# A change to a kernel

A Trainium2 kernel in Tile. Each change is traced through the code before it is run; then its result is given, and at the end why.

## The inputs

From the reference program:

~~~python
D_MODEL = 1024
BATCH = 1
SEQ = 256
DEPTH = 1
N_MEM = 256
NORM_EPS = 1e-6
NEG_INF = -1e30
MIX_WIDTH = D_MODEL
MOBA_WIDTH = MIX_WIDTH // 2
RET_WIDTH = MIX_WIDTH - MOBA_WIDTH
MOBA_HEAD_DIM = 64
MOBA_HEADS = MOBA_WIDTH // MOBA_HEAD_DIM
MOBA_BLOCK = 256
MOBA_TOPK = 3
MOBA_Q_BLOCK = 32
ROPE_THETA = 500000.0
ROPE_DIM = MOBA_HEAD_DIM // 4
RET_HEADS = 4
RET_V_DIM = RET_WIDTH // RET_HEADS
RET_QK_DIM = RET_V_DIM // 2
RET_CHUNK = 128
RET_THETA = 10000.0
CROSS_HEADS = 4
CROSS_HEAD_DIM = D_MODEL // CROSS_HEADS
D_FF = -(-8 * D_MODEL // (3 * 256)) * 256
W_MQ = MOBA_WIDTH
W_MK = MOBA_WIDTH
W_MV = MOBA_WIDTH
W_RQ = RET_HEADS * RET_QK_DIM
W_RK = RET_HEADS * RET_QK_DIM
W_RV = RET_WIDTH
W_RG = RET_WIDTH
IN_PROJ_WIDTH = W_MQ + W_MK + W_MV + W_RQ + W_RK + W_RV + W_RG
DEPTH_2 = 2
Q_BLOCK = 128
D_FF_2 = 4 * D_MODEL
N_EVEN = (DEPTH_2 + 1) // 2
N_ODD = DEPTH_2 // 2
A_HEADS = 8
A_HEAD_DIM = 64
A_WIDTH = A_HEADS * A_HEAD_DIM
A_ROT_DIM = A_HEAD_DIM // 4
def setup_inputs(seed=0):
    out = dict(first_inputs(seed))
    for name, value in second_inputs(seed + 1).items():
        if name != "x":
            out[name + "_2"] = value
    return out
def setup_inputs(seed=0):
    import zlib
    import numpy as np
    out = dict(_drawn_inputs(seed))
    spreads = {}
    factors = {'norm_mix_pre_2': 2.751,
     'norm_mix_post_2': 4.777,
     'norm_ffn_pre_2': 4.437,
     'norm_ffn_post_2': 4.962,
     'odd_q_norm_2': 8.0,
     'odd_kv_norm_2': 6.608}
    for name, (base, spread) in spreads.items():
        noise = np.random.default_rng([zlib.crc32(name.encode()), seed]).standard_normal(out[name].shape)
        drawn = base * np.exp(spread * noise) if base else spread * noise
        out[name] = __import__('jax').numpy.asarray(drawn.astype(out[name].dtype))
    for name, factor in factors.items():
        out[name] = (out[name] * factor).astype(out[name].dtype)
    return out
~~~

## The kernel

This version passes the check below. Parts that the changes do not touch are left out, as marked.

~~~python
import math
from contextlib import ExitStack
import numpy as np
import concourse.bass as bass
import concourse.tile as tile
from concourse import mybir
F32 = mybir.dt.float32
F32R = mybir.dt.float32r
BF = mybir.dt.bfloat16
I32 = mybir.dt.int32
AF = mybir.ActivationFunctionType
ALU = mybir.AluOpType
AX = mybir.AxisListType
PSUM = bass.MemoryType.PSUM
P = 128
S = 256
NB = S // P
DM = 1024
EPS = 1e-6
NEG = -1e30
GONE = -3e38
THETA = 500000.0
F_SWI = 2816
F_MLP = 4096
CHAIN = 6
_C = {}
# ... lines 27 to 31 left out
N_CONST = _n
def constants():
    c = np.zeros((P, N_CONST), np.float32)
    def put(name, a):
        lo, hi = _C[name]
        c[:, lo:hi] = np.asarray(a, np.float32).reshape(-1, hi - lo)
# ... lines 38 to 49 left out
    def tables(inv):
        ang = (pos[:, None] * inv[None, :].astype(f)).astype(f)
        cc, ss = np.cos(ang), np.sin(ang)
        cc = np.concatenate([cc, cc], 1).reshape(NB, P, -1).transpose(1, 0, 2)
        ss = np.concatenate([-ss, ss], 1).reshape(NB, P, -1).transpose(1, 0, 2)
        return cc.reshape(P, -1), ss.reshape(P, -1)
# ... lines 56 to 64 left out
def _cols(*spans):
    return np.concatenate([np.arange(a, b) for a, b in spans])
def _wide(kts, widths, nk=2):
    out, c = [], 0
    for w in widths:
        out += [(k, min(nk, kts - k), c, c + w) for k in range(0, kts, nk)]
        c += w
    return out
def _down(kts, per_group, nk=2):
    return [(k, nk, c, c + 512) for g in range(0, kts, per_group) for c in (0, 512)
            for k in range(g, g + per_group, nk)]
_W5 = [512] * 8
WEIGHTS = {
# ... lines 78 to 99 left out
PRE = {
# ... lines 101 to 104 left out
COLS = {}
# ... lines 106 to 110 left out
N_COLS = _n
GAINS = {
# ... lines 113 to 116 left out
def pack(w, cols, blocks):
    if cols is not None:
        w = w[:, cols]
    parts = []
    for k, nk, a, b in blocks:
        t = w[k * P:(k + nk) * P, a:b].reshape(nk, P, b - a).transpose(1, 0, 2)
        parts.append(t.ravel())
    return np.ascontiguousarray(np.concatenate(parts))
class Group:
    def __init__(self, kern, name, n, pool=None, bufs=None):
        self.kern, self.name, self.n, self.pool, self.bufs = kern, name, n, pool, bufs
        self.got = []
    def __getitem__(self, i):
        while len(self.got) <= i:
            self.got.append(self.kern.wblock(self.name, self.pool, self.bufs))
        return self.got[i]
class Later:
    def __init__(self):
        self.hi = self.lo = self.r = None
class Kern:
    def __init__(self, tc, ins, out, ctx, debug=None):
        self.tc, self.nc, self.ins, self.out, self.ctx = tc, tc.nc, ins, out, ctx
        self.debug = debug
        pool = lambda n, b, **k: ctx.enter_context(tc.tile_pool(name=n, bufs=b, **k))
# ... lines 141 to 151 left out
        self.due = []
    def after(self, n, fn):
        d = [n, fn]
        self.due.append(d)
        return d
    def tick(self):
        for d in self.due:
            d[0] -= 1
        while True:
            ready = [d for d in self.due if d[0] <= 0]
            if not ready:
                return
            self.due.remove(ready[0])
            ready[0][1]()
    def flush(self):
        while self.due:
            self.due.pop(0)[1]()
    def need(self, handles):
        for d in handles:
            if any(d is x for x in self.due):
                self.due = [x for x in self.due if x is not d]
                d[1]()
    @staticmethod
    def take(gen, n=1):
        for _ in range(n):
            if next(gen, gen) is gen:
                return False
        return True
    @staticmethod
    def run_all(gen):
        for _ in gen:
            pass
    def wblock(self, name, pool=None, bufs=None):
        nc = self.nc
        k, nk, a, b = WEIGHTS[name][3][self.widx[name]]
# ... lines 187 to 190 left out
        src = self.ins["W_" + name]
        raw = self.wraw.tile([P, nk * n], F32, name="wraw", tag="wraw")
        nc.sync.dma_start(raw, bass.AP(tensor=src.tensor, offset=src.offset + off, ap=[[nk * n, P], [1, nk * n]]))
        pool = pool or self.whl
        hi = pool.tile([P, nk * n], F32R, name="whi", tag="whi", bufs=bufs)
        lo = pool.tile([P, nk * n], F32R, name="wlo", tag="wlo", bufs=bufs)
# ... lines 197 to 200 left out
    def gain(self, name, n=DM):
        inp, layer = GAINS[name]
        g = self.ins[inp]
        t = self.gpool.tile([P, n], F32, name="gain", tag="gain")
        self.nc.sync.dma_start(t, bass.AP(tensor=g.tensor, offset=g.offset + layer * n, ap=[[0, P], [1, n]]))
        return t
    def col(self, name):
        a, b = COLS[name]
        return self.gcols[:, a:b]
    def c(self, name):
        a, b = _C[name]
        return self.consts[:, a:b]
    def st(self, n=1):
        return self.small.tile([P, n], F32, name="st", tag=f"st{n}", bufs=16 if n == 1 else 6)
    def rsqrt(self, ms, n=1):
        r = self.st(n)
        self.nc.gpsimd.tensor_tensor(r, ms, self.mhalf[:, :n], op=ALU.pow)
        return r
    def times(self, r, by):
        t = self.st()
        self.nc.vector.tensor_scalar(t, r, by, None, op0=ALU.mult)
        return t
    def mean_sq(self, parts, n, scale=None):
        nc = self.nc
        sums = []
        sc = float(n) ** -0.5
        if scale is not None:
            sc = self.times(scale, sc)
        for x in parts:
            junk = self.scr.tile([P, 512], BF, name="junk", tag="junk", bufs=2)
            s = self.st()
            nc.scalar.activation(junk[:, :x.shape[1]], x, AF.Square, scale=sc, accum_out=s)
            sums.append(s)
        e = self.st()
        if len(sums) == 2:
            nc.vector.scalar_tensor_tensor(e, sums[0], EPS, sums[1], op0=ALU.add, op1=ALU.add)
        else:
            nc.vector.tensor_scalar(e, sums[0], EPS, None, op0=ALU.add)
        return self.rsqrt(e)
    def tp(self):
        return self.psum.tile([P, 4, P], F32, name="tp", tag="tp", bufs=2)
    def split(self, hi, lo, src, a, m, g=None):
        nc = self.nc
        tp = self.tp()
        for j in range(m):
            nc.tensor.transpose(tp[:, j, :], src(j), self.ident)
        s = slice(a, a + m)
        t = tp[:, :m, :]
        if g is not None:
            t = self.scr.tile([P, 4, P], F32, name="xg", tag="xg", bufs=4)[:, :m, :]
            nc.vector.tensor_mul(t, tp[:, :m, :], g[:, :, None].to_broadcast([P, m, P]))
        nc.scalar.activation(hi[:, s, :], t, AF.Copy)
        nc.vector.tensor_sub(lo[:, s, :], t, hi[:, s, :].bitcast(F32))
    def parts(self, n, name="h", pool=None, bufs=2):
        h = Later()
        pool = pool or self.act
        h.hi = pool.tile([P, n, P], F32R, name=name + "hi", tag=name + "hi", bufs=bufs)
        h.lo = pool.tile([P, n, P], F32R, name=name + "lo", tag=name + "lo", bufs=bufs)
        h.wait = []
        return h
    def split_later(self, h, delay, src, a, m, g=None):
        h.wait.append(self.after(delay, lambda: self.split(h.hi, h.lo, src, a, m, g)))
    def pre(self, x, g, delay=0, pool=None, name="h"):
        h = self.parts(8, name, pool)
        for i in range(2):
            self.split_later(h, delay + i, lambda j, i=i: x[:, (4 * i + j) * P:(4 * i + j + 1) * P], 4 * i, 4, g[:, 4 * i:4 * i + 4])
        h.r = self.mean_sq([x[:, :512], x[:, 512:]], DM)
        return h
    def mm3(self, ps, pairs, start=True, stop=True):
        nc = self.nc
        n = len(pairs)
        for i, (ah, al, bh, bl) in enumerate(pairs):
            nc.tensor.matmul(ps, ah, bh, start=start and i == 0, stop=False)
            nc.tensor.matmul(ps, ah, bl, start=False, stop=False)
            nc.tensor.matmul(ps, al, bh, start=False, stop=stop and i == n - 1)
    @staticmethod
    def pairs(h, block, base=0):
        k, nk, hi, lo = block
        return [(h.hi[:, k - base + j, :], h.lo[:, k - base + j, :], hi[:, j, :], lo[:, j, :]) for j in range(nk)]
    def proj(self, h, grp, done, tag="mm"):
        ps = None
        for i in range(grp.n):
            b = grp[i]
            if ps is None:
                self.need(h.wait)
                w = b[2].shape[2]
                ps = self.psum.tile([P, 512], F32, name=tag, tag=tag, bufs={"mm": 2, "acc": 4}[tag])[:, :w]
            pairs = self.pairs(h, b)
            for n, p in enumerate(pairs):
                last = i == grp.n - 1 and n == len(pairs) - 1
                self.mm3(ps, [p], start=i == 0 and n == 0, stop=last)
                if last:
                    done(ps)
                self.tick()
                yield
    def both(self, h, name, n, done):
        grp = Group(self, name, n)
        for b in range(NB):
            yield from self.proj(h[b], grp, lambda ps, b=b: done(b, ps))
    def scaled(self, out, ps, r):
        self.nc.scalar.activation(out, ps, AF.Copy, scale=r)
    def rope(self, t, heads, off, rd, cc, ss):
        nc = self.nc
        hf = rd // 2
        v = t[:, :, off:off + rd]
        ta = self.ph.tile([P, 512], F32, name="ra", tag="ra", bufs=1)[:, :heads * rd].rearrange("p (h d) -> p h d", h=heads)
        tb = self.ph.tile([P, 512], F32, name="rb", tag="rb", bufs=1)[:, :heads * rd].rearrange("p (h d) -> p h d", h=heads)
        bc = lambda a, w: a[:, None, :].to_broadcast([P, heads, w])
        nc.vector.tensor_mul(ta, v, bc(cc, rd))
        nc.vector.tensor_mul(tb[:, :, :hf], v[:, :, hf:], bc(ss[:, :hf], hf))
        nc.vector.tensor_mul(tb[:, :, hf:], v[:, :, :hf], bc(ss[:, hf:], hf))
        nc.vector.tensor_add(v, ta, tb)
    def copy(self, eng, out, src):
        if eng == "s":
            self.nc.scalar.activation(out, src, AF.Copy)
        else:
            self.nc.vector.tensor_copy(out, src)
    def trans(self, out, src, n, eng="s"):
        tp = self.tp()
        w = src(0).shape[1]
        for j in range(n):
            self.nc.tensor.transpose(tp[:w, j, :], src(j), self.ident)
        self.copy(eng, out, tp[:w, :n, :])
    def post(self, b, halves, g):
        nc = self.nc
        mg = []
        for i, ps in enumerate(halves):
            t = self.scr.tile([P, 512], F32, name="xg", tag="xg", bufs=4)
            nc.vector.tensor_mul(t, ps, g[:, 512 * i:512 * (i + 1)])
            mg.append(t)
        r = self.mean_sq(halves, DM)
        for i in range(2):
            s = slice(512 * i, 512 * (i + 1))
            nc.vector.scalar_tensor_tensor(self.x[b][:, s], mg[i], r, self.x[b][:, s], op0=ALU.mult, op1=ALU.add)
    def close(self, b, halves, g_post, g_next, nxt):
        self.post(b, halves, g_post)
        self.dbg(b)
        if g_next is None:
            o = self.out
            for i in range(2):
                self.nc.sync.dma_start(bass.AP(tensor=o.tensor, offset=o.offset + b * P * DM + 512 * i, ap=[[DM, P], [1, 512]]),
                                       self.x[b][:, 512 * i:512 * i + 512])
        else:
            nxt[b] = self.pre(self.x[b], g_next, CHAIN)
    def dbg(self, b):
        if self.debug is not None:
            d, i = self.debug
            i[b] += 1
            self.nc.sync.dma_start(d[i[b] - 1, b * P:(b + 1) * P, :], self.x[b])
    def out_proj(self, name, hT, g_post, g_next, nxt):
        grps = [Group(self, name, 4) for _ in range(2)]
        def one(b):
            ps = []
            for i in range(2):
                yield from self.proj(hT[b], grps[i], ps.append, "acc")
            self.close(b, ps, g_post, g_next, nxt)
        return [one(b) for b in range(NB)]
    @staticmethod
    def units(n_heads, nk, rows):
        per = 512 // nk
        step = 2 if rows else 1
        return [[h0 + i + step * j for j in range(per)] for h0 in range(0, n_heads, per * step) for i in range(step)]
    def attend(self, jobs):
        nc = self.nc
        n = len(jobs)
        live = {}
        def scores(u):
            j = jobs[u]
            nk, heads = j["nk"], j["heads"]
            nu, per, scale = 512 // nk, 512 // j["dv"], j.get("scale", 1.0)
            sp = self.psum.tile([P, nu, nk], F32, name="s", tag="acc", bufs=4)
            pr = self.ph.tile([P, nu, nk], F32, name="pr", tag="pr", bufs=3)
            mx = self.st(nu)
            for i, h in enumerate(heads):
                qs, ks = j["q"](h), j["k"](h)
                for p in range(len(qs)):
                    nc.tensor.matmul(sp[:, i, :], qs[p], ks[p], start=p == 0, stop=p == len(qs) - 1)
            if j["bias"] is None:
                nc.vector.tensor_reduce(mx, sp, op=ALU.max, axis=AX.X, negate=True)
                if scale != 1.0:
                    nc.vector.tensor_scalar(mx, mx, scale, None, op0=ALU.mult)
            rs = j["sums"]
            for i, h in enumerate(heads):
                r, m = rs(h), mx[:, i:i + 1]
                if j["bias"] is None:
                    nc.scalar.activation(pr[:, i, :], sp[:, i, :], AF.Exp, bias=m, scale=scale, accum_out=r)
                else:
                    sm = self.ph.tile([P, S], F32, name="sm", tag="sm", bufs=2)[:, :nk]
                    nc.vector.tensor_tensor_reduce(sm, sp[:, i, :], j["bias"], scale=-1.0, scalar=3e38, op0=ALU.add,
                                                   op1=ALU.min, accum_out=m)
                    nc.scalar.activation(pr[:, i, :], sm, AF.Exp, bias=m, scale=-1.0, accum_out=r)
            live[u] = pr
        def turn(u):
            j = jobs[u]
            nck = j["nk"] // P
            pr = live[u]
            pt = self.ph.tile([P, 4, P], F32, name="pt", tag="pt", bufs=2)
            self.trans(pt, lambda i: pr[:, i // nck, (i % nck) * P:(i % nck + 1) * P], 4, j["eng"])
            live[u] = pt
        def values(u):
            j = jobs[u]
            nck, dv, pt = j["nk"] // P, j["dv"], live.pop(u)
            for i, h in enumerate(j["heads"]):
                op, c0 = j["bank"](h)
                for c in range(nck):
                    nc.tensor.matmul(op[:, c0:c0 + dv], pt[:, i * nck + c, :], j["v"](h, c), start=c == 0, stop=c == nck - 1)
                j["end"](h)
        for t in range(n + 2):
            if t < n:
                scores(t)
                yield
            if t >= 2:
                values(t - 2)
                yield
            if 1 <= t <= n:
                turn(t - 1)
                yield
    def jobs(self, n_heads, nk, q, k, v, dv, bias, o, done, scale=1.0, rows=False, eng="s"):
        nc = self.nc
        per = 512 // dv
        banks, left = {}, {}
        def bank(h):
            i = h // per
            if "op" not in banks.setdefault(i, {}):
                banks[i]["op"] = self.psum.tile([P, 512], F32, name="o", tag="mm", bufs=2)
            return banks[i]["op"], (h % per) * dv
        def sums(h):
            i = h // per
            if "rs" not in banks.setdefault(i, {}):
                banks[i]["rs"] = self.st(per)
            return banks[i]["rs"][:, h % per:h % per + 1]
        def end(h):
            i = h // per
            left[i] = left.get(i, per) - 1
            if left[i]:
                return
            ri = self.st(per)
            nc.vector.reciprocal(ri, banks[i]["rs"])
            nc.vector.tensor_mul(o[:, i * 512:(i + 1) * 512].rearrange("p (h d) -> p h d", d=dv),
                                 banks[i]["op"].rearrange("p (h d) -> p h d", d=dv),
                                 ri[:, :, None].to_broadcast([P, per, dv]))
            done(i)
        return [dict(nk=nk, heads=hs, q=q, k=k, v=v, dv=dv, bias=bias, scale=scale, bank=bank, sums=sums, end=end,
                     eng=eng[u % len(eng)]) for u, hs in enumerate(self.units(n_heads, nk, rows))]
    def mingle(self, main, fill, k):
        for i, _ in enumerate(main):
            self.take(fill, k(i) if callable(k) else k)
    def run(self):
        nc, ins = self.nc, self.ins
        self.ident = self.const.tile([P, P], F32, name="ident")
        nc.sync.dma_start(self.ident, ins["ident"])
        self.gcols = self.const.tile([P, N_COLS], F32, name="gcols")
        self.mhalf = self.const.tile([P, 8], F32, name="mhalf")
# ... lines 454 to 462 left out
    def tables(self):
        nc = self.nc
        n = NB * 24
        pi = self.const.tile([P, NB], I32, name="posi")
        p = self.ins["positions_2"]
        nc.sync.dma_start(pi, bass.AP(tensor=p.tensor, offset=p.offset, ap=[[1, P], [P, NB]]))
        pf = self.const.tile([P, NB], F32, name="posf")
        nc.vector.tensor_copy(pf, pi)
        self.cc = self.const.tile([P, NB, 48], F32, name="cc")
        self.ss = self.const.tile([P, NB, 48], F32, name="ss")
        with self.tc.tile_pool(name="ang", bufs=1) as ap:
            ang = ap.tile([P, n], F32, name="ang")
            for b in range(NB):
                nc.vector.tensor_scalar(ang[:, 24 * b:24 * b + 24], self.c("inv"), pf[:, b:b + 1], None, op0=ALU.mult)
            kk = ap.tile([P, n], F32, name="kk")
# ... lines 478 to 491 left out
            sn = ap.tile([P, NB, 24], F32, name="sn")
            cs = ap.tile([P, NB, 24], F32, name="cs")
            ab = ap.tile([P, n], F32, name="ab")
            hp = ap.tile([P, 1], F32, name="hp")
# ... lines 496 to 504 left out
    def memory(self):
        nc, tc, ins = self.nc, self.tc, self.ins
        bl = range(NB)
        self.mem_ctx = ExitStack()
        mp = self.mem_ctx.enter_context(tc.tile_pool(name="memkv", bufs=1))
        self.mkT = mp.tile([P, NB, 8, P], F32, name="mkT")
        self.mv = [mp.tile([P, DM], F32, name=f"mv{b}") for b in bl]
        with tc.tile_pool(name="mem", bufs=2) as wp:
            self.ph = wp
            hm = []
            for b in bl:
                t = wp.tile([P, DM], F32, name="mem", tag="mem")
# ... lines 517 to 523 left out
            def keys(i):
                def done(b, ps):
                    t = wp.tile([P, 512], F32, name="mk", tag="mk")
                    self.scaled(t, ps, hm[b].r)
                    self.after(4, lambda: self.trans(self.mkT[:, b, 4 * i:4 * i + 4, :], lambda j: t[:, j * P:(j + 1) * P], 4))
                return done
            def vals(i):
                return lambda b, ps: self.scaled(self.mv[b][:, 512 * i:512 * i + 512], ps, hm[b].r)
            self.run_all(self.both(hm, "w_ckv", 4, keys(0)))
            for b in bl:
                t = self.res.tile([P, DM], F32, name=f"x{b}", tag=f"x{b}")
                nc.sync.dma_start(t, ins["x"][0, b * P:(b + 1) * P, :])
                self.x.append(t)
            self.consts = self.const.tile([P, N_CONST], F32, name="consts")
# ... lines 538 to 545 left out
    def mixer1(self, h):
        nc, tc = self.nc, self.tc
        bl = range(NB)
        nxt = [None, None]
        with tc.tile_pool(name="mix1", bufs=1) as wp:
            self.ph = wp
            T = lambda shape, name, **k: wp.tile(shape, F32, name=name, tag=name, **k)
# ... lines 553 to 561 left out
            q8 = []
            def gate(b, ps):
                nc.scalar.activation(mix[b][:, 512:], ps, AF.Silu, scale=h[b].r)
                q8.append(self.times(h[b].r, 0.125))
            def ret_qk(b, ps):
                t = T([P, 512], "qk", bufs=2)
                self.scaled(t, ps, h[b].r)
# ... lines 569 to 574 left out
                else:
                    nc.vector.tensor_mul(d.rearrange("p (h d) -> p h d", d=64), t3[:, :4], bc("qdec"))
                def turn():
                    self.trans(rqT[b], lambda j: t[:, j * P:(j + 1) * P], 2)
                    self.trans(rkT[b], lambda j: t[:, 256 + j * P:256 + (j + 1) * P], 2)
                    if b:
                        self.trans(rqdT, lambda j: d[:, j * P:(j + 1) * P], 2)
                self.after(6, turn)
            def ret_v(b, ps):
                self.scaled(rv[b], ps, h[b].r)
                if b:
                    self.after(2, state_of)
                self.after(3, lambda: inner(b))
            state = T([P, 2, 2, P], "state")
            def state_of():
                sp = self.psum.tile([P, 2, 2, P], F32, name="state", tag="acc", bufs=4)
                nc.vector.memset(state, 0.0)
                for j in range(2):
                    nc.tensor.matmul(sp[:, j].rearrange("p i v -> p (i v)"), rkd[:, P * j:P * j + P],
                                     rv[0][:, 2 * P * j:2 * P * (j + 1)], start=True, stop=True)
                for i in range(2):
                    s = slice(64 * i, 64 * i + 64)
                    nc.vector.tensor_copy(state[s, :, i, :], sp[s, :, i, :])
            def inner(b):
                at = [self.psum.tile([P, 2, P], F32, name="at", tag="acc", bufs=4) for _ in range(2)]
                for hd in range(4):
                    s = slice(64 * (hd % 2), 64 * (hd % 2) + 64)
                    nc.tensor.matmul(at[hd % 2][:, hd // 2, :], rkT[b][s, hd // 2, :], rqT[b][s, hd // 2, :], start=True, stop=True)
                am = T([P, 4, P], "am", bufs=2)
                dec = self.c("decay").rearrange("p (h i) -> p h i", h=4)
                for i in range(2):
                    nc.vector.tensor_mul(am[:, i::2, :], at[i], dec[:, i::2, :])
                self.after(3, lambda: outer(b, am))
            def outer(b, am):
                ro = self.psum.tile([P, 4, P], F32, name="ro", tag="acc", bufs=4)
                for hd in range(4):
                    if b:
                        nc.tensor.matmul(ro[:, hd, :], rqdT[:, hd // 2, :], state[:, hd // 2, hd % 2, :], start=True, stop=False)
                    nc.tensor.matmul(ro[:, hd, :], am[:, hd, :], rv[b][:, P * hd:P * hd + P], start=not b, stop=True)
                sq = T([P, 4, P], "am", bufs=2)
                nc.scalar.activation(sq, ro, AF.Square, scale=P ** -0.5)
                ms = self.st(4)
                nc.vector.tensor_reduce(ms, sq, op=ALU.add, axis=AX.X)
# ... lines 618 to 622 left out
                nc.vector.tensor_mul(mix[b][:, 512:], mix[b][:, 512:], m.rearrange("p h d -> p (h d)"))
            def moba_qk(which):
                def done(b, ps):
                    t = T([P, 512], "qk", bufs=2)
                    self.scaled(t, ps, (h[b].r, q8[b])[which])
                    self.rope(t.rearrange("p (h d) -> p h d", d=64), 8, 0, 16,
                              self.c("mcc")[:, 16 * b:16 * b + 16], self.c("mss")[:, 16 * b:16 * b + 16])
                    self.after(4, lambda: self.trans((kT[:, b], qT[b])[which], lambda j: t[:, j * P:(j + 1) * P], 4))
                return done
            self.run_all(self.both(h, "w_in", 4, gate))
            self.run_all(self.both(h, "w_in", 4, ret_qk))
            self.run_all(self.both(h, "w_in", 4, ret_v))
            self.run_all(self.both(h, "w_in", 4, moba_qk(0)))
            self.run_all(self.both(h, "w_in", 4, moba_qk(1)))
            mv = self.both(h, "w_in", 4, lambda b, ps: self.scaled(vv[b], ps, h[b].r))
            self.take(mv, 8)
            hT = {}
            gp, gn = self.gain("g_post_mix"), self.col("g_pre_cross")
            def turned(b):
                def done(i):
                    hT[b] = self.parts(8)
                    self.split_later(hT[b], 0, lambda j: mix[b][:, 512 + j * P:512 + (j + 1) * P], 4, 4)
                    self.split_later(hT[b], 3, lambda j: mix[b][:, j * P:(j + 1) * P], 0, 4)
                return done
            jobs = []
            rows = lambda hd: slice(64 * (hd % 2), 64 * (hd % 2) + 64)
            for b in bl:
                nk = P * (b + 1)
                jobs += self.jobs(8, nk, lambda hd, b=b: [qT[b][rows(hd), hd // 2, :]],
                                  lambda hd, b=b: [kT[rows(hd), 0:b + 1, hd // 2, :]],
                                  lambda hd, c: vv[c][:, 64 * hd:64 * hd + 64], 64,
                                  self.c("cmask")[:, S - nk:], mix[b][:, :512], turned(b), rows=True)
            out = self.out_proj("w_out", hT, gp, gn, nxt)
            self.weave(self.attend(jobs), [mv, out[0]], 1, lambda g: g is mv or 0 in hT)
            self.run_all(mv)
            self.run_all(out[0])
            self.run_all(out[1])
        return nxt
    def weave(self, main, fills, k, ready):
        fills = list(fills)
        for _ in main:
            self.tick()
            n = k
            while n and fills and ready(fills[0]):
                if self.take(fills[0]):
                    n -= 1
                else:
                    fills.pop(0)
    def cross(self, h):
        tc = self.tc
        bl = range(NB)
        nxt = [None, None]
        with tc.tile_pool(name="cross", bufs=1) as wp:
            self.ph = wp
            T = lambda shape, name, **k: wp.tile(shape, F32, name=name, tag=name, **k)
            qT = [T([P, 8, P], f"cqT{b}") for b in bl]
            def quer(i):
                def done(b, ps):
                    t = T([P, 512], "cq", bufs=3)
                    self.scaled(t, ps, h[b].r)
                    self.after(3, lambda: self.trans(qT[b][:, 4 * i:4 * i + 4, :], lambda j: t[:, j * P:(j + 1) * P], 4))
                return done
            self.run_all(self.both(h, "w_cq", 4, quer(0)))
            last = self.both(h, "w_cq", 4, quer(1))
            self.take(last, 8)
            hT = {}
            gp, gn = self.gain("g_post_cross"), self.col("g_pre_ffn")
            def turned(b, o):
                def done(i):
                    if b not in hT:
                        hT[b] = self.parts(8)
                    self.split_later(hT[b], 2, lambda j: o[:, 512 * i + j * P:512 * i + (j + 1) * P], 4 * i, 4)
                return done
            jobs = []
            for b in bl:
                o = T([P, DM], "co", bufs=2)
                jobs += self.jobs(4, S, lambda hd, b=b: [qT[b][:, 2 * hd + j, :] for j in range(2)],
                                  lambda hd: [self.mkT[:, :, 2 * hd + j, :] for j in range(2)],
                                  lambda hd, c: self.mv[c][:, 256 * hd:256 * hd + 256], 256, None, o, turned(b, o),
                                  scale=1.0 / 16)
            out = self.out_proj("w_co", hT, gp, gn, nxt)
            self.weave(self.attend(jobs), [last, out[0]], 2, lambda g: g is last or (0 in hT and len(hT[0].wait) == 2))
            self.run_all(last)
            self.run_all(out[0])
            self.run_all(out[1])
        self.mem_ctx.close()
        return nxt
    def feed(self, *a):
        with self.tc.tile_pool(name="feed", bufs=2) as self.ph:
            return self.feed_in(*a)
    def feed_in(self, h, name_up, name_down, n_groups, hidden, kts, g_post, g_next):
        bl = range(NB)
        nxt = [None, None]
        acc = {}
        tail = 4 // kts
        gp = self.gain(g_post)
        gn = self.col(g_next) if g_next else None
        f = {}
        def up(g):
            grp = Group(self, name_up, 4)
            for b in bl:
                def done(ps, b=b):
                    t = hidden(b, ps, h[b].r)
                    f[g, b] = self.parts(kts, "f", self.ph, 4)
                    f[g, b].src = lambda j: t[:, j * P:(j + 1) * P]
                self.run_all(self.proj(h[b], grp, done))
        def turn(g, b):
            self.split(f[g, b].hi, f[g, b].lo, f[g, b].src, 0, kts)
        def down(g, b, w):
            for i in range(2):
                if g == 0:
                    acc[b, i] = self.psum.tile([P, 512], F32, name="acc", tag="acc", bufs=4)
                for n in range(kts // 2):
                    bk = w[i][n]
                    self.mm3(acc[b, i], self.pairs(f[g, b], bk, g * kts), start=g == 0 and n == 0,
                             stop=g == n_groups - 1 and n == kts // 2 - 1)
                    self.tick()
                    self.tick()
            if g == n_groups - 1:
                self.close(b, [acc[b, 0], acc[b, 1]], gp, gn, nxt)
        def down_w():
            return [Group(self, name_down, kts // 2, self.ph, 5) for _ in range(2)]
        for g in range(n_groups):
            up(g)
            turn(g, 0)
            if g and g - 1 < n_groups - tail:
                w = down_w()
                down(g - 1, 0, w)
                turn(g, 1)
                down(g - 1, 1, w)
            else:
                turn(g, 1)
        ws = [down_w() for _ in range(tail)]
        for b in bl:
            for n in range(tail):
                down(n_groups - tail + n, b, ws[n])
        return nxt
    def swiglu(self, h):
        nc = self.nc
        def hidden(b, ps, r):
            t = self.ph.tile([P, 512], F32, name="hid", tag="hid")
            u = self.ph.tile([P, 512], F32, name="hid2", tag="hid2")
            nc.scalar.activation(t[:, :256], ps[:, :256], AF.Silu, scale=r)
            nc.vector.scalar_tensor_tensor(u[:, :256], ps[:, 256:], r, t[:, :256], op0=ALU.mult, op1=ALU.mult)
            return u
        return self.feed(h, "w_gate_up", "w_down", 11, hidden, 2, "g_post_ffn", "mix_pre0")
    def mlp(self, h, layer, g_next):
        nc = self.nc
        def hidden(b, ps, r):
            t = self.ph.tile([P, 512], F32, name="hid", tag="hid")
            u = self.ph.tile([P, 512], F32, name="hid2", tag="hid2")
            nc.scalar.activation(t, ps, AF.Relu, scale=r)
            nc.vector.tensor_mul(u, t, t)
            return u
        return self.feed(h, f"mlp1_{layer}", f"mlp2_{layer}", 8, hidden, 4, f"ffn_post{layer}", g_next)
    def mixer2(self, h):
        nc, tc = self.nc, self.tc
        bl = range(NB)
        nxt = [None, None]
        cc, ss = self.cc, self.ss
        with tc.tile_pool(name="mix2", bufs=1) as wp:
            self.ph = wp
            T = lambda shape, name, **k: wp.tile(shape, F32, name=name, tag=name, **k)
            kxT = T([P, NB, P], "kxT")
            wx = [T([P, 16], f"wx{b}") for b in bl]
            cw = T([P, 4, 3], "cw")
# ... lines 789 to 791 left out
            q8 = []
            def first(b, ps):
                t = T([P, 2, 64], "kx", bufs=2)
                for i in range(2):
                    self.scaled(t[:, i, :], ps[:, :64], h[b].r)
                self.rope(t, 2, 0, 16, cc[:, b, :16], ss[:, b, :16])
                self.after(4, lambda: self.trans(kxT[:, b:b + 1, :], lambda j: t.rearrange("p i d -> p (i d)"), 1))
                self.scaled(wx[b], ps[:, 64:80], self.times(h[b].r, 1.0 / 32))
                self.scaled(gc[b][:, :384], ps[:, 80:], h[b].r)
                q8.append(self.times(h[b].r, 0.125))
            qxT = [T([P, 8, P], f"qxT{b}") for b in bl]
            qT = [T([P, 4, P], f"qT{b}") for b in bl]
            kT = T([P, NB, 4, P], "kT")
            vv = [T([P, 512], f"vv{b}") for b in bl]
            def roped(out, r):
                def done(b, ps):
                    t = T([P, 512], "qk", bufs=2)
                    self.scaled(t, ps, r(b))
                    self.rope(t.rearrange("p (h d) -> p h d", d=64), 8, 0, 16, cc[:, b, :16], ss[:, b, :16])
                    self.after(4, lambda: self.trans(out(b), lambda j: t[:, j * P:(j + 1) * P], 4))
                return done
            one = lambda b: h[b].r
            self.run_all(self.both(h, "e_in", 4, first))
            for i in range(2):
                self.run_all(self.both(h, "e_in", 4, roped(lambda b, i=i: qxT[b][:, 4 * i:4 * i + 4, :], one)))
            score = [T([P, P * (b + 1)], f"sc{b}") for b in bl]
            def index():
                for b in bl:
                    nk = P * (b + 1)
                    nu = 512 // nk
                    start = True
                    for heads in self.units(16, nk, True):
                        sp = self.psum.tile([P, nu, nk], F32, name="sx", tag="acc", bufs=4)
                        for i, hd in enumerate(heads):
                            s = slice(64 * (hd % 2), 64 * (hd % 2) + 64)
                            nc.tensor.matmul(sp[:, i, :], qxT[b][s, hd // 2, :], kxT[s, :b + 1, :], start=True, stop=True)
                        rel = T([P, 512], "rel", bufs=2).rearrange("p (i k) -> p i k", i=nu)
                        nc.scalar.activation(rel, sp, AF.Relu)
                        for i, hd in enumerate(heads):
                            prev = self.c("cmask")[:, S - nk:] if start else score[b]
                            start = False
                            nc.vector.scalar_tensor_tensor(score[b], rel[:, i, :], wx[b][:, hd:hd + 1], prev,
                                                           op0=ALU.mult, op1=ALU.add)
                        yield
                    for _ in range(8):
                        m8 = self.st(8)
                        nc.vector.max(m8, score[b])
                        nc.vector.match_replace(score[b], in_to_replace=m8, in_values=score[b], imm_value=GONE)
                    nc.vector.tensor_scalar(score[b], score[b], -2e38, NEG, op0=ALU.is_gt, op1=ALU.mult)
                    nc.vector.tensor_add(score[b], score[b], self.c("cmask")[:, S - nk:])
            def qkv():
                yield from self.both(h, "e_in", 4, roped(lambda b: qT[b], lambda b: q8[b]))
                yield from self.both(h, "e_in", 4, roped(lambda b: kT[:, b], one))
                yield from self.both(h, "e_in", 4, lambda b, ps: self.scaled(vv[b], ps, h[b].r))
            fill = qkv()
            self.take(fill, 8)
# ... lines 848 to 853 left out
            def conv1(b, ps):
                self.scaled(gc[b][:, 384:], ps[:, :128], h[b].r)
                nc.vector.scalar_tensor_tensor(gc[b][:, :256], ps[:, 128:], h[b].r, gc[b][:, :256], op0=ALU.mult, op1=ALU.mult)
            def conv2(b, ps):
                nc.vector.scalar_tensor_tensor(gc[b][:, 256:], ps[:, :256], h[b].r, gc[b][:, 256:], op0=ALU.mult, op1=ALU.mult)
                self.scaled(gb[b][:, :128], ps[:, 256:], h[b].r)
                y = ys[b] = T([P, 4, P], f"y{b}")
                def turn():
                    a = b * P
                    self.trans(uT[:, :, 2 + a:2 + a + P], lambda j: gc[b][:, j * P:(j + 1) * P], 4)
                    for j in range(4):
                        nc.vector.tensor_scalar(y[:, j, :], uT[:, j, a:a + P], cw[:, j, 0:1], None, op0=ALU.mult)
                        for i in (1, 2):
                            nc.vector.scalar_tensor_tensor(y[:, j, :], uT[:, j, a + i:a + i + P], cw[:, j, i:i + 1],
                                                           y[:, j, :], op0=ALU.mult, op1=ALU.add)
                self.after(3, turn)
            def conv3(b, ps):
                self.scaled(gb[b][:, 128:], ps, h[b].r)
                def turn():
                    y = ys[b]
                    tp = self.tp()
                    for j in range(4):
                        nc.tensor.transpose(tp[:, j, :], gb[b][:, j * P:(j + 1) * P], self.ident)
                    nc.vector.tensor_mul(y, y, tp)
                ready[b] = self.after(3, turn)
            ys, ready = {}, {}
            def conv():
                yield from self.both(h, "e_in", 4, conv1)
                yield from self.both(h, "e_in", 4, conv2)
                yield from self.both(h, "e_in", 4, conv3)
            def turned(b):
                def done(i):
                    def conv_part():
                        self.need([ready[b]])
                        hi, lo, s = hT[b].hi, hT[b].lo, slice(4, 8)
                        nc.scalar.activation(hi[:, s, :], ys[b], AF.Copy)
                        nc.vector.tensor_sub(lo[:, s, :], ys[b], hi[:, s, :].bitcast(F32))
                    def start():
                        hT[b] = self.parts(8)
                        self.split_later(hT[b], 3, lambda j: mix[b][:, j * P:(j + 1) * P], 0, 4)
                        hT[b].wait.append(self.after(3, conv_part))
                    begun[b] = start
                return done
# ... lines 897 to 911 left out
            out = self.out_proj("e_out", hT, gp, gn, nxt)
            self.run_all(out[0])
            self.run_all(out[1])
        return nxt
    def mla(self, h):
        nc, tc = self.nc, self.tc
        bl = range(NB)
        nxt = [None, None]
        with tc.tile_pool(name="mla", bufs=1) as wp:
            self.ph = wp
            T = lambda shape, name, **k: wp.tile(shape, F32, name=name, tag=name, **k)
            low = {}
            kr = [T([P, 1, 32], f"kr{b}") for b in bl]
            def down(name, w):
                g = self.col({"dkv": "kv_norm", "dq": "q_norm"}[name])
                def done(b, ps):
                    r = h[b].r
                    t = T([P, 384], "low", bufs=2)
                    nc.scalar.activation(t[:, :w], ps[:, :w], AF.Copy)
                    m = w // P
                    hh = low[name, b] = self.parts(m, "l" + name, wp)
                    self.split_later(hh, 3, lambda j: t[:, j * P:(j + 1) * P], 0, m, g)
                    rn = self.mean_sq([ps[:, :w]], w, scale=r)
                    hh.r = self.st()
                    if name == "dq":
                        nc.vector.tensor_scalar(hh.r, rn, r, 96.0 ** -0.5, op0=ALU.mult, op1=ALU.mult)
                    else:
                        nc.vector.tensor_scalar(hh.r, rn, r, None, op0=ALU.mult)
                        self.scaled(kr[b][:, 0, :], ps[:, 256:288], r)
                        self.rope(kr[b], 1, 0, 32, self.cc[:, b, 16:], self.ss[:, b, 16:])
                return done
            self.run_all(self.both(h, "dkv", 4, down("dkv", 256)))
            self.run_all(self.both(h, "dq", 4, down("dq", 384)))
            kT = T([96, NB, 16, P], "kT")
            vv = [T([P, DM], f"vv{b}") for b in bl]
            qT = [T([96, 16, P], f"qT{b}") for b in bl]
            def up_kv(i):
                def done(b, ps):
                    r = low["dkv", b].r
                    ps = ps.rearrange("p (h d) -> p h d", d=128)
                    t = T([P, 4, 96], "kt", bufs=3)
                    self.scaled(t[:, :, :64], ps[:, :, :64], r)
                    nc.vector.tensor_copy(t[:, :, 64:], kr[b].to_broadcast([P, 4, 32]))
                    self.scaled(vv[b][:, 256 * i:256 * i + 256].rearrange("p (h d) -> p h d", d=64), ps[:, :, 64:], r)
                    self.after(2, lambda: self.trans(kT[:, b, 4 * i:4 * i + 4, :], lambda j: t[:, j, :], 4, "v"))
                return done
            def up_q(i, b):
                def done(ps):
                    t = T([P, 4, 96], "kt", bufs=3)
                    self.scaled(t, ps.rearrange("p (h d) -> p h d", d=96), low["dq", b].r)
                    self.rope(t, 4, 64, 32, self.cc[:, b, 16:], self.ss[:, b, 16:])
                    self.after(3, lambda: self.trans(qT[b][:, 4 * i:4 * i + 4, :], lambda j: t[:, j, :], 4, "v"))
                return done
            for i in range(4):
                self.run_all(self.both([low["dkv", b] for b in bl], "ukv", 1, up_kv(i)))
            uq = [Group(self, "uq", 2) for _ in range(4)]
            for i in range(4):
                self.run_all(self.proj(low["dq", 0], uq[i], up_q(i, 0)))
            def second():
                for i in range(4):
                    yield from self.proj(low["dq", 1], uq[i], up_q(i, 1))
            fill = second()
            hT = {}
            def turned(b, o):
                def done(i):
                    if b not in hT:
                        hT[b] = self.parts(8)
                    self.split_later(hT[b], 2, lambda j: o[:, 512 * i + j * P:512 * i + (j + 1) * P], 4 * i, 4)
                return done
# ... lines 981 to 988 left out
            out = self.out_proj("w_o", hT, gp, gn, nxt)
            self.weave(self.attend(jobs), [fill, out[0]], 1, lambda g: g is fill or (0 in hT and len(hT[0].wait) == 2))
            self.run_all(out[0])
            self.run_all(out[1])
# ... lines 993 to 995 left out
    for name, (src, layer, cols, blocks) in WEIGHTS.items():
# ... lines 997 to 999 left out
    for src, _ in GAINS.values():
# ... lines 1001 to 1006 left out
def body(tc, ins, out, debug=None):
    with ExitStack() as ctx:
        k = Kern(tc, ins, out, ctx, debug)
        with tc.manual_schedule(engines={mybir.EngineType.PE}):
            k.run()
def kernel(**inputs):
# ... lines 1013 to 1016 left out
    for name, a in arrays_of(inputs).items():
        arrays[f"in_{name}_dram"] = a
        ins[name] = nc.dram_tensor(f"in_{name}_dram", a.shape, mybir.dt.from_np(a.dtype), kind="ExternalInput").ap()
    out = nc.dram_tensor("out_0_dram", (1, S, DM), F32, kind="ExternalOutput").ap()
# ... lines 1021 to 1025 left out
~~~

## The check

Each version is built for the chip and then run in the instruction-level simulator with its race detector on. The run must end, and the outputs must be finite and agree with the reference within bounds. A version can fail by a data race, a semaphore race, a deadlock, NaN or inf, wrong values, a read of memory that it has not written, or a refusal by the build. The simulator fills memory that was never written with NaN and refuses most reads of bytes that still belong to an earlier tile. Tile gives a tile its slot at its first write; tiles of one tag take their slots in the order in which the code first writes them, while other ready work may be reordered; a deadlock over slots is found when the kernel is built.

## Change 1, to the kernel above

~~~diff
--- before.py
+++ after.py
@@ -264,7 +264,9 @@
         h = self.parts(8, name, pool)
         for i in range(2):
             self.split_later(h, delay + i, lambda j, i=i: x[:, (4 * i + j) * P:(4 * i + j + 1) * P], 4 * i, 4, g[:, 4 * i:4 * i + 4])
-        h.r = self.mean_sq([x[:, :512], x[:, 512:]], DM)
+        def scale():
+            h.r = self.mean_sq([x[:, :512], x[:, 512:]], DM)
+        h.wait.append(self.after(delay + 1, scale))
         return h
     def mm3(self, ps, pairs, start=True, stop=True):
         nc = self.nc
@@ -297,6 +299,11 @@
         grp = Group(self, name, n)
         for b in range(NB):
             yield from self.proj(h[b], grp, lambda ps, b=b: done(b, ps))
+    def lead(self, h, *groups):
+        groups = [(Group(self, name, n), done) for name, n, done in groups]
+        for b in range(NB):
+            for grp, done in groups:
+                yield from self.proj(h[b], grp, lambda ps, b=b, done=done: done(b, ps))
     def scaled(self, out, ps, r):
         self.nc.scalar.activation(out, ps, AF.Copy, scale=r)
     def rope(self, t, heads, off, rd, cc, ss):
@@ -366,6 +373,8 @@
         live = {}
         def scores(u):
             j = jobs[u]
+            if j["ready"]:
+                j["ready"]()
             nk, heads = j["nk"], j["heads"]
             nu, per, scale = 512 // nk, 512 // j["dv"], j.get("scale", 1.0)
             sp = self.psum.tile([P, nu, nk], F32, name="s", tag="acc", bufs=4)
@@ -415,7 +424,7 @@
             if 1 <= t <= n:
                 turn(t - 1)
                 yield
-    def jobs(self, n_heads, nk, q, k, v, dv, bias, o, done, scale=1.0, rows=False, eng="s"):
+    def jobs(self, n_heads, nk, q, k, v, dv, bias, o, done, scale=1.0, rows=False, eng="s", ready=None):
         nc = self.nc
         per = 512 // dv
         banks, left = {}, {}
@@ -441,7 +450,7 @@
                                  ri[:, :, None].to_broadcast([P, per, dv]))
             done(i)
         return [dict(nk=nk, heads=hs, q=q, k=k, v=v, dv=dv, bias=bias, scale=scale, bank=bank, sums=sums, end=end,
-                     eng=eng[u % len(eng)]) for u, hs in enumerate(self.units(n_heads, nk, rows))]
+                     eng=eng[u % len(eng)], ready=ready) for u, hs in enumerate(self.units(n_heads, nk, rows))]
     def mingle(self, main, fill, k):
         for i, _ in enumerate(main):
             self.take(fill, k(i) if callable(k) else k)
@@ -629,8 +638,7 @@
                               self.c("mcc")[:, 16 * b:16 * b + 16], self.c("mss")[:, 16 * b:16 * b + 16])
                     self.after(4, lambda: self.trans((kT[:, b], qT[b])[which], lambda j: t[:, j * P:(j + 1) * P], 4))
                 return done
-            self.run_all(self.both(h, "w_in", 4, gate))
-            self.run_all(self.both(h, "w_in", 4, ret_qk))
+            self.run_all(self.lead(h, ("w_in", 4, gate), ("w_in", 4, ret_qk)))
             self.run_all(self.both(h, "w_in", 4, ret_v))
             self.run_all(self.both(h, "w_in", 4, moba_qk(0)))
             self.run_all(self.both(h, "w_in", 4, moba_qk(1)))
@@ -680,11 +688,14 @@
                 def done(b, ps):
                     t = T([P, 512], "cq", bufs=3)
                     self.scaled(t, ps, h[b].r)
-                    self.after(3, lambda: self.trans(qT[b][:, 4 * i:4 * i + 4, :], lambda j: t[:, j * P:(j + 1) * P], 4))
+                    turns[b].append(self.after(3, lambda: self.trans(qT[b][:, 4 * i:4 * i + 4, :], lambda j: t[:, j * P:(j + 1) * P], 4)))
                 return done
-            self.run_all(self.both(h, "w_cq", 4, quer(0)))
-            last = self.both(h, "w_cq", 4, quer(1))
-            self.take(last, 8)
+            turns = [[], []]
+            last = self.lead(h, ("w_cq", 4, quer(0)), ("w_cq", 4, quer(1)))
+            self.take(last, 20)
+            def queries():
+                self.run_all(last)
+                self.need(turns[1])
             hT = {}
             gp, gn = self.gain("g_post_cross"), self.col("g_pre_ffn")
             def turned(b, o):
@@ -699,7 +710,7 @@
                 jobs += self.jobs(4, S, lambda hd, b=b: [qT[b][:, 2 * hd + j, :] for j in range(2)],
                                   lambda hd: [self.mkT[:, :, 2 * hd + j, :] for j in range(2)],
                                   lambda hd, c: self.mv[c][:, 256 * hd:256 * hd + 256], 256, None, o, turned(b, o),
-                                  scale=1.0 / 16)
+                                  scale=1.0 / 16, ready=(None, queries)[b])
             out = self.out_proj("w_co", hT, gp, gn, nxt)
             self.weave(self.attend(jobs), [last, out[0]], 2, lambda g: g is last or (0 in hT and len(hT[0].wait) == 2))
             self.run_all(last)
@@ -718,14 +729,17 @@
         gp = self.gain(g_post)
         gn = self.col(g_next) if g_next else None
         f = {}
-        def up(g):
-            grp = Group(self, name_up, 4)
+        def up(gs):
+            grps = {g: Group(self, name_up, 4) for g in gs}
             for b in bl:
-                def done(ps, b=b):
-                    t = hidden(b, ps, h[b].r)
-                    f[g, b] = self.parts(kts, "f", self.ph, 4)
-                    f[g, b].src = lambda j: t[:, j * P:(j + 1) * P]
-                self.run_all(self.proj(h[b], grp, done))
+                for g in gs:
+                    def done(ps, b=b, g=g):
+                        t = hidden(b, ps, h[b].r)
+                        f[g, b] = self.parts(kts, "f", self.ph, 4)
+                        f[g, b].src = lambda j: t[:, j * P:(j + 1) * P]
+                        if g < 2:
+                            self.after(6, lambda: turn(g, b))
+                    self.run_all(self.proj(h[b], grps[g], done))
         def turn(g, b):
             self.split(f[g, b].hi, f[g, b].lo, f[g, b].src, 0, kts)
         def down(g, b, w):
@@ -742,15 +756,22 @@
                 self.close(b, [acc[b, 0], acc[b, 1]], gp, gn, nxt)
         def down_w():
             return [Group(self, name_down, kts // 2, self.ph, 5) for _ in range(2)]
-        for g in range(n_groups):
-            up(g)
-            turn(g, 0)
-            if g and g - 1 < n_groups - tail:
+        up([0, 1])
+        for g in range(2, n_groups + 1):
+            if g < n_groups:
+                up([g])
+                turn(g, 0)
+            if g - 1 < n_groups - tail:
                 w = down_w()
+                if g == 2:
+                    for b in bl:
+                        down(0, b, w)
+                    w = down_w()
                 down(g - 1, 0, w)
-                turn(g, 1)
+                if g < n_groups:
+                    turn(g, 1)
                 down(g - 1, 1, w)
-            else:
+            elif g < n_groups:
                 turn(g, 1)
         ws = [down_w() for _ in range(tail)]
         for b in bl:
@@ -811,9 +832,9 @@
                     self.after(4, lambda: self.trans(out(b), lambda j: t[:, j * P:(j + 1) * P], 4))
                 return done
             one = lambda b: h[b].r
-            self.run_all(self.both(h, "e_in", 4, first))
-            for i in range(2):
-                self.run_all(self.both(h, "e_in", 4, roped(lambda b, i=i: qxT[b][:, 4 * i:4 * i + 4, :], one)))
+            quer = [roped(lambda b, i=i: qxT[b][:, 4 * i:4 * i + 4, :], one) for i in range(2)]
+            self.run_all(self.lead(h, ("e_in", 4, first), ("e_in", 4, quer[0])))
+            self.run_all(self.both(h, "e_in", 4, quer[1]))
             score = [T([P, P * (b + 1)], f"sc{b}") for b in bl]
             def index():
                 for b in bl:
@@ -940,8 +961,7 @@
                         self.scaled(kr[b][:, 0, :], ps[:, 256:288], r)
                         self.rope(kr[b], 1, 0, 32, self.cc[:, b, 16:], self.ss[:, b, 16:])
                 return done
-            self.run_all(self.both(h, "dkv", 4, down("dkv", 256)))
-            self.run_all(self.both(h, "dq", 4, down("dq", 384)))
+            self.run_all(self.lead(h, ("dkv", 4, down("dkv", 256)), ("dq", 4, down("dq", 384))))
             kT = T([96, NB, 16, P], "kT")
             vv = [T([P, DM], f"vv{b}") for b in bl]
             qT = [T([96, 16, P], f"qT{b}") for b in bl]
~~~

### Trace

1. Hunks in order.
 - `pre`: `h.r` is set by a deferred `scale`, due at `delay + 1`, listed in `h.wait`; tags `st1`, `junk`.
 - `lead`: a new generator, b outer, groups inner; PSUM tag `mm`, weight tags `whi`/`wlo`.
 - `attend`/`jobs`: a `ready` callback before `scores`.
 - `mixer1`: gate and ret_qk go through `lead`.
 - `cross`: both query groups in `lead`, `take(last, 20)`, `queries` for b=1; tags `cq`, `mm`, `acc`, `hhi`.
 - `feed_in`: `up([0, 1])`, turns deferred by 6 ticks for g<2, down(0) moved to g==2; tags `fhi`/`flo` (4), `hid2` (2), `tp` (2).
 - `mixer2`, `mla`: `lead` for first with quer[0], and for dkv with dq.

2. Is `h.r` read before `scale` assigns it? Every printed reader (among them `gate`, `ret_v`, `quer`, `hidden`, `first`, `down` in mla, `keys`, `vals`) is a `done` callback of `proj` or runs inside one. `proj` runs `self.need(h.wait)` before it makes `ps`, and `scale` is in that list, so the attribute exists and its write is traced before the reader. Does `x[b]` change in between? After `close(0)` the 32 ticks of `one(1)` pass 7 at once. For b=1, the first projection of h[0] gives 8 ticks, and `need` forces the rest. `post` next writes `x[b]` only after that sublayer. In memory() the call of `pre` is left out, but `keys` also reaches `hm[b].r` through `proj`.

3. `st1` has 16 slots. Per `pre` four are written, most of them short-lived. In mla five per `done` make 20 over four calls, as before in a different order. Long-lived: r0, r1 and four `hh.r`, six, plus at most four temporaries: 10 of 16.

4. Do eight weight blocks fit at once? In `lead`, block order is group 1 blocks 0-3, group 2 blocks 0-3 (b=0), then b=1 reads the same `got` entries, so `widx` advances as it did. Live: 8 in `whl`. Its bufs line is left out, but `out_proj` already holds `grps[0]` and `grps[1]`, four each, across `one(0)` and `one(1)`, and PE order is fixed; a build that passes has at least eight slots of this tag. `up([0, 1])` also holds 4+4, and dkv+dq 4+4.

5. mixer1: gate(0) ends at yield 8, ret_qk(0) at 16, gate(1) at 24, ret_qk(1) at 32. The `qk` tile of b=0 is transposed six ticks after 16, before the next two users. `q8` is still appended in the order b=0, b=1. Part of ret_qk is left out; its calls still come b=0 then b=1, before `ret_v`.

6. mixer2: `kx` has 2 tiles, one per b. `qk` gets quer0(0), quer0(1), quer1(0), quer1(1), each transposed 4 ticks after its `done`, with at least 8 ticks to the next. The `low` tag in mla (2): dkv0 ends at 8 and splits at 10, dq0 at 16 and 18, dkv1 writes at 24, when dkv0's transposes have been issued. `ldkvhi` and `ldqhi` are separate tags of 2. Each third writer therefore finds a tile whose PE readers precede it.

7. cross: `take(last, 20)` leaves b=0 finished at 16; quer(0) of b=0 is turned at yield 10, quer(1) at 18. So `qT[0]` is written before `scores(0)`. Three weave yields (scores 0, scores 1, turn 0) take 6 more, to 26. Then `scores(2)` calls `queries`: `last` is suspended, not running, so `run_all` finishes its 6 yields; `need(turns[1])` emits the remaining turn. For job 3 the generator is exhausted and nothing is due. `weave` then gets False from `take` and pops it. `qT[1]` is complete before its first read.

8. Banks there: the half-done projection holds one `mm`, and `o` opens and ends inside one `values` call (two heads of 256), so two suffice; at `scores(2)` no `o` is open. `out[0]` can now start after `values(1)` at t=3, when hT[0] has two waits. By then s0..s3 are all traced, so its `acc` tile follows them; at most ten takes follow, fewer than the 16 that reach `close`. `hhi` has two slots: h[0] was last read by b=0's projections, h[1] by `last`, which is done, so hT finds both. `cq` has 3: the fourth tile follows the turn at yield 10.

9. `feed_in`, turns. Order of `done`: (0,0), (1,0), (0,1), (1,1). A turn due after 6 ticks runs within the next projection of 8; for (1,1), one tick is in its own iteration and five in `up([2])`. The lambda takes `g`, `b` from `done`'s defaults, so it does not drift. `hid2` with 2 slots: each is transposed before the next-but-one `done`.

10. Can `fhi` run out? At g=2, f[0,0], f[1,0], f[0,1], f[1,1] fill all 4, and `turn(2, 0)` is coded before `down(0, b, w)`. It is the fifth tile, and its slot comes only from matmuls coded later. Is that a cycle? PE order: transposes of turn(2,0) into `tp`, then down(0,0), down(0,1). The transposes need no `f` slot, only one of 2 `tp`. Only the copy into f[2,0].hi (and the subtract for lo) waits. down(0,0) needs f[0,0], `acc` and weight blocks, none of which depends on f[2,0], and other ready work on those engines may go ahead of the blocked copy. After down(0,0), f[0,0] is free and the copy goes; turn(2,1) takes f[0,1]'s slot, with down(0,1) already issued. The first-write order f20, f21 agrees with the code. No cycle closes.

11. Indices: swiglu (11 groups, tail 2) does down 0 and 1 at g=2, 2..8 at g=3..9, turn(10,1) at g=10, nothing at g=11, then 9 and 10. mlp (8, tail 1): 0..6 at g=2..7, nothing at g=8, then 7. `down_w` order keeps the blocks in sequence, and the five slots take mlp's four blocks. `start=g == 0 and n == 0` still opens each `acc` bank first; four banks, 2 KiB each, fill the tag, and nothing else in feed uses it.

12. Weighing: all readers of the moved `h.r` sit behind `need`, and every slot count closes. The riskiest place is step 10's fifth `fhi` tile, closed by `down(0, b, w)` not depending on it; the second is `whl`, closed by `out_proj`'s eight live blocks. The forecast is a pass, with the remaining doubt on slots.

Verdict before the run: it passes the check (chance of passing: 82 in 100).

### Result

The version passed the check.

## Why change 1 passed

A near version read memory that it had not written, or went out of bounds:

~~~text
RuntimeError: Attempt to read data for sbuf tensor cqT1_1639 (id: 336) accessed memory that's potentially conflicting with
  - kT_606 (line 559, 
~~~

From that version to this one:

~~~diff
--- before.py
+++ after.py
@@ -374,4 +374,6 @@
         def scores(u):
             j = jobs[u]
+            if j["ready"]:
+                j["ready"]()
             nk, heads = j["nk"], j["heads"]
             nu, per, scale = 512 // nk, 512 // j["dv"], j.get("scale", 1.0)
@@ -423,5 +425,5 @@
                 turn(t - 1)
                 yield
-    def jobs(self, n_heads, nk, q, k, v, dv, bias, o, done, scale=1.0, rows=False, eng="s"):
+    def jobs(self, n_heads, nk, q, k, v, dv, bias, o, done, scale=1.0, rows=False, eng="s", ready=None):
         nc = self.nc
         per = 512 // dv
@@ -449,5 +451,5 @@
             done(i)
         return [dict(nk=nk, heads=hs, q=q, k=k, v=v, dv=dv, bias=bias, scale=scale, bank=bank, sums=sums, end=end,
-                     eng=eng[u % len(eng)]) for u, hs in enumerate(self.units(n_heads, nk, rows))]
+                     eng=eng[u % len(eng)], ready=ready) for u, hs in enumerate(self.units(n_heads, nk, rows))]
     def mingle(self, main, fill, k):
         for i, _ in enumerate(main):
@@ -687,8 +689,12 @@
                     t = T([P, 512], "cq", bufs=3)
                     self.scaled(t, ps, h[b].r)
-                    self.after(3, lambda: self.trans(qT[b][:, 4 * i:4 * i + 4, :], lambda j: t[:, j * P:(j + 1) * P], 4))
+                    turns[b].append(self.after(3, lambda: self.trans(qT[b][:, 4 * i:4 * i + 4, :], lambda j: t[:, j * P:(j + 1) * P], 4)))
                 return done
+            turns = [[], []]
             last = self.lead(h, ("w_cq", 4, quer(0)), ("w_cq", 4, quer(1)))
             self.take(last, 20)
+            def queries():
+                self.run_all(last)
+                self.need(turns[1])
             hT = {}
             gp, gn = self.gain("g_post_cross"), self.col("g_pre_ffn")
@@ -705,5 +711,5 @@
                                   lambda hd: [self.mkT[:, :, 2 * hd + j, :] for j in range(2)],
                                   lambda hd, c: self.mv[c][:, 256 * hd:256 * hd + 256], 256, None, o, turned(b, o),
-                                  scale=1.0 / 16)
+                                  scale=1.0 / 16, ready=(None, queries)[b])
             out = self.out_proj("w_co", hT, gp, gn, nxt)
             self.weave(self.attend(jobs), [last, out[0]], 2, lambda g: g is last or (0 in hT and len(hT[0].wait) == 2))
~~~

The easiest place to break is the second block's queries in `cross`. `qT[1]` is filled by transposes deferred with `self.after(3, ...)`, while `attend` reads it through `j["q"](h)`.

Without the callback, `take(last, 20)` leaves 12 of 32 yields, taken two per weave step. Scores 0, scores 1 and turn 0 bring the count to 26. The transpose of `quer(0)` fires at yield 25, so `scores(2)` is safe. Scores 2, values 0 and turn 1 bring it to 32. `quer(1)` for b=1 finishes on yield 32, and that yield's own tick leaves its transpose two ticks short. `scores(3)` is traced next, reading chunks 4 to 7 of `qT[1]` before their writer exists in the program.

That matches the near message: a read of `cqT1_1639` in memory conflicting with `kT_606`, an older tile. The message does not print the reading instruction, but only jobs 2 and 3 read `qT[1]`, and job 2 reads chunks 0 to 3, which are written by then, so the count leaves `scores(3)`.

Here `ready=(None, queries)[b]` runs at the head of `scores(2)`: `self.run_all(last)` issues the six yields left and `self.need(turns[1])` emits the transpose still due. The deciding rule is that the writer must be traced before the reader.

The trace in hindsight. The forecast was right. Step 7 decided it: 26 yields by `scores(2)`, six left, then `need(turns[1])`. It named the protection without working out that the reader at risk is `scores(3)`; step 12 ranked the `fhi` tile and `whl` as riskier.

Step 2 is false in "the 32 ticks of one(1)": `one` runs two projections of 8 ticks, 16 in all. Step 8 itself uses "the 16 that reach `close`". Its conclusion stands, since 16 exceeds the 7 needed.

Steps 4 and 5 rested partly on left-out lines. The pass settles the doubt over eight live `whl` blocks and the fifth `fhi` tile for the build and simulator only; a chip run is not run.

To carry over. When a projection is interleaved with attention and its result is written by a delayed transpose, count yields and ticks up to each reader, including the last job, or find the line that forces both the generator and the pending transpose before the read.
